# A change to a kernel

A Trainium2 kernel in raw Bass for eight cores. Each change is traced through the code before it is run; then its result is given, and at the end why.

## The inputs

From the reference program:

~~~python
D_MODEL = 1024
BATCH = 1
SEQ = 1024
DEPTH = 1
CONV_CH = D_MODEL
CONV_WIDTH = 31
HEAD_DIM = 128
HEADS_PER_GROUP = 4
ATTN_GROUPS = ((128, 1), (512, 4), (2048, 16))
N_GROUPS = len(ATTN_GROUPS)
N_ATTN_HEADS = HEADS_PER_GROUP * N_GROUPS
ATTN_WIDTH = N_ATTN_HEADS * HEAD_DIM
ATTN_OUT_WIDTH = HEADS_PER_GROUP * HEAD_DIM
BLOCK = 128
D_FF = 2816
EPS = 1e-6
IN_WIDTH = 2 * CONV_CH + 3 * ATTN_WIDTH + 2 * D_MODEL
kernel_name = "hybrid_conformer_dilated_attn_block"
_drawn_inputs = setup_inputs
def setup_inputs(seed: int = 0) -> dict:
    key = jax.random.key(seed)
    ks = jax.random.split(key, 24)
    def w(k, shape, fan_in):
        return jax.random.normal(k, shape, jnp.float32) * (fan_in ** -0.5)
    def gain(k, shape):
        return 1.0 + 0.02 * jax.random.normal(k, shape, jnp.float32)
    def small(k, shape):
        return 0.02 * jax.random.normal(k, shape, jnp.float32)
    Lr = DEPTH
    return {
        "x": jax.random.normal(ks[0], (BATCH, SEQ, D_MODEL), jnp.float32),
        "ffn1_norm": gain(ks[1], (Lr, D_MODEL)),
        "ffn1_w_gate": w(ks[2], (Lr, D_MODEL, D_FF), D_MODEL),
        "ffn1_w_up": w(ks[3], (Lr, D_MODEL, D_FF), D_MODEL),
        "ffn1_w_down": w(ks[4], (Lr, D_FF, D_MODEL), D_FF),
        "mix_norm": gain(ks[5], (Lr, D_MODEL)),
        "w_in": w(ks[6], (Lr, D_MODEL, IN_WIDTH), D_MODEL),
        "conv_dw_kernel": w(ks[7], (Lr, CONV_WIDTH, CONV_CH), CONV_WIDTH),
        "conv_dw_bias": small(ks[8], (Lr, CONV_CH)),
        "conv_ln_gain": gain(ks[9], (Lr, CONV_CH)),
        "conv_ln_bias": small(ks[10], (Lr, CONV_CH)),
        "conv_w_out": w(ks[11], (Lr, CONV_CH, D_MODEL), CONV_CH),
        "attn_w_out": w(ks[12], (Lr, ATTN_OUT_WIDTH, D_MODEL), ATTN_OUT_WIDTH),
        "w_o": w(ks[13], (Lr, D_MODEL, D_MODEL), D_MODEL),
        "ffn2_norm": gain(ks[14], (Lr, D_MODEL)),
        "ffn2_w_gate": w(ks[15], (Lr, D_MODEL, D_FF), D_MODEL),
        "ffn2_w_up": w(ks[16], (Lr, D_MODEL, D_FF), D_MODEL),
        "ffn2_w_down": w(ks[17], (Lr, D_FF, D_MODEL), D_FF),
        "final_norm": gain(ks[18], (D_MODEL,)),
    }
def setup_inputs(seed=0):
    import zlib
    import numpy as np
    out = dict(_drawn_inputs(seed))
    spreads = {}
    factors = {'ffn1_norm': 6.014,
     'mix_norm': 6.257,
     'conv_dw_bias': 34.26,
     'conv_ln_gain': 172.755,
     'conv_ln_bias': 177.68,
     'ffn2_norm': 28.902,
     'final_norm': 24.284}
    for name, (base, spread) in spreads.items():
        noise = np.random.default_rng([zlib.crc32(name.encode()), seed]).standard_normal(out[name].shape)
        drawn = base * np.exp(spread * noise) if base else spread * noise
        out[name] = __import__('jax').numpy.asarray(drawn.astype(out[name].dtype))
    for name, factor in factors.items():
        out[name] = (out[name] * factor).astype(out[name].dtype)
    return out
~~~

## The kernel

This version passes the check below. Parts that the changes do not touch are left out, as marked.

~~~python
from contextlib import ExitStack
import numpy as np
import concourse.bass as bass
from concourse import mybir
F32 = mybir.dt.float32
F32R = mybir.dt.float32r
ALU = mybir.AluOpType
ACT = mybir.ActivationFunctionType
AXX = mybir.AxisListType.X
CORES = 8
P = 128
SEQ = 1024
D_MODEL = 1024
KT = D_MODEL // P
D_FF = 2816
FT = D_FF // P
TAPS = 31
# ... lines 18 to 26 left out
TOKENS = 704
# ... lines 28 to 41 left out
FIRST_TILE = tuple(sum(CHUNKS[:c]) for c in range(len(CHUNKS)))
GRANULE = 512
# ... lines 44 to 49 left out
    for _i in range(_n):
# ... lines 51 to 61 left out
N_LOADS = len(LOADS)
LANDED = []
for _d, (_, _w) in enumerate(LOADS):
    _n = 32 if _w == STAGE else 16
    LANDED.append(_n + (LANDED[_d - 2] if _d >= 2 else 0))
F_OPS = []
for _d, (_g, _w) in enumerate(LOADS):
    _down = [_c for _c in range(len(CHUNKS)) if _d - D_DOWN[_c] in (0, 1)]
    _wide = CHUNKS[_down[0]] * P if _down else GRANULE
    _at = 0 if _w == STAGE else 3
    _first = 0
    while _first < _w:
# ... lines 74 to 76 left out
        F_OPS.append((_d, _at + _first, _g + _first, _n, _wide))
# ... lines 78 to 100 left out
for _n in range(len(FF2) + 1):
    if _n < len(FF2):
        S_UP2.append(_take(KT if FF2[_n] == 512 else KT // 2))
    if _n >= 1:
        S_DOWN2.append(_take(FF2[_n - 1] // P))
N_SLABS = _next
N_DMAS = N_SLABS // 2
SLAB = 1024
# ... lines 109 to 115 left out
for _d in range(N_DMAS):
# ... lines 117 to 120 left out
    _free.append(_slot)
    _before = [_e for _e in range(_d) if SLOT[_e] == _slot]
    SLOT.append(_slot)
    LAST_IN_SLOT.append(_before[-1] if _before else None)
    LOAD_NUMBER.append(len(_before) + 1)
# ... lines 126 to 144 stand in the diff
        BANK_USES.append(BANK_USES[-8])
    B_DOWN.append(len(BANK_USES))
    for _j in range(KT):
        BANK_USES += [("down", KT * _c + _j)] * 2
BANK_FROM = len(BANK_USES) % 8
N_DOWN1 = KT * len(CHUNKS)
# ... lines 151 to 157 stand in the diff
        def sem(name):
            return ctx.enter_context(nc.semaphore(name))
# ... lines 160 to 166 stand in the diff
        slopes = alloc("slopes", [P, N_SLOPES])
        eps = alloc("eps", [P, 1])
        scores_odd = alloc("scores_odd", [P, KEYS])
        rstd = scores_odd[:, 0:TOKENS]
# ... lines 171 to 176 left out
        row_sq = alloc("row_sq", [P, 2, 2])
        row_rstd = alloc("row_rstd", [P, 2])
        with ExitStack() as model:
            h_hi = alloc("h_hi", [P, KT, TOKENS], F32R, model)
# ... lines 181 to 186 stand in the diff
            a_hi = alloc("a_hi", [P, SLOTS, P], F32R, attention)
            a_lo = alloc("a_lo", [P, SLOTS, P], F32R, attention)
            n_hi = alloc("n_hi", [P, KT, P], F32R, attention)
            n_lo = alloc("n_lo", [P, KT, P], F32R, attention)
            late_raw = alloc("late_raw", [P, 2, 2 * SLAB], F32, attention)
            alloc("attention_rest", [P, 2 * KT * TOKENS - KEYS - 2 * D_MODEL - 2 * SLOTS * P - 2 * KT * P - 4 * SLAB], F32,
# ... lines 193 to 197 left out
        with ExitStack() as second:
            last_raw = alloc("last_raw", [P, 3, 2 * SLAB], F32, second)
            alloc("attention_place", [P, 2 * KT * TOKENS - 6 * SLAB], F32, second)
            f2_hi = alloc("f2_hi", [P, FT, P], F32R, second)
            f2_lo = alloc("f2_lo", [P, FT, P], F32R, second)
            alloc("x_own_place", [P, sum(BLOCKS) * SLOTS * P + D_MODEL - 2 * FT * P], F32, second)
# ... lines 204 to 210 stand in the diff
            gbuf, hid = squares2[:, 0], squares2[:, 1]
# ... lines 212 to 217 stand in the diff
                y_square = alloc("y_square", [P, KT, P], F32, squares)
            alloc("z_place", [P, KT, 2, CONV_EACH], F32, mixer)
            with ExitStack() as gating:
                u_gate = alloc("u_gate", [P, 2, 2 * CONV_EACH], F32, gating)
                u_val = alloc("u_val", [P, 2, 2 * CONV_EACH], F32, gating)
            with ExitStack() as queries:
                q_tok = alloc("q_tok", [P, 2, SLOTS * P], F32, queries)
            scores_even = alloc("scores_even", [P, KEYS], F32, mixer)
            s_buf = (scores_even, scores_odd)
            ln_rstd = alloc("ln_rstd", [P, P], F32, mixer)
            k_t = [alloc(f"k_t{g}", [P, SLOTS, BLOCKS[g] * P], F32, mixer) for g in range(GROUPS)]
            q_t = [alloc(f"q_t{g}", [P, SLOTS, P], F32, mixer) for g in range(GROUPS)]
# ... lines 230 to 235 stand in the diff
            sq_row = alloc("sq_row", [P, 512], F32, last)
            alloc("ln_place", [P, 2 * KT * 2 * CONV_EACH // 2 + KEYS + P - 3 * D_MODEL - 512], F32, last)
            key_raw = alloc("key_raw", [P, 2, 2 * SLAB], F32, last)
            m_lo = alloc("m_lo", [P, KT, P], F32R, last)
            x2 = alloc("x2", [P, D_MODEL], F32, last)
            h2_hi = alloc("h2_hi", [P, KT, P], F32R, last)
            h2_lo = alloc("h2_lo", [P, KT, P], F32R, last)
            g2 = alloc("g2", [P, 2, 512], F32, last)
        ps = ctx.enter_context(nc.psum_tensor("ps", [P, 8, 512], F32))
        def pair(b):
            return ps[:, b % 8:b % 8 + 2, 0:PART]
# ... lines 247 to 250 left out
        def parts(ap):
            return ap.rearrange("p (h t) -> p h t", h=2)
        def conv_columns(ap):
            return ap[:, NEAR:TOKENS].rearrange("p (s j) -> p s j", s=2)[:, :, CONV_FROM:NEAR_EACH]
# ... lines 255 to 268 left out
        first_landed = [sem(f"first_landed{i}") for i in range(3)]
        taps_loaded, first_added = sem("taps_loaded"), sem("first_added")
        load_landed = [sem(f"load_landed{i}") for i in range(2)]
# ... lines 272 to 275 left out
            sem("w_made"))
        first_act, second_act = sem("first_act"), sem("second_act")
        normed, t1_made, t3_made, t2_made, t4_made = (
# ... lines 279 to 285 stand in the diff
        prep_rounded, prep_ready = sem("prep_rounded"), sem("prep_ready")
        squared, square_added = sem("squared"), sem("square_added")
        mean_ready, rooted, rstd_ready = sem("mean_ready"), sem("rooted"), sem("rstd_ready")
        gate_ready, gate_scaled, gate_act, gate_weighted = (
            sem("gate_ready"), sem("gate_scaled"), sem("gate_act"), sem("gate_weighted"))
        up_ready, hid_made, f_rounded, f_ready = sem("up_ready"), sem("hid_made"), sem("f_rounded"), sem("f_ready")
# ... lines 292 to 322 left out
        def flat(ap):
            return ap.rearrange("p a b -> p (a b)")
        def raw_slot(d):
            n = SLOT[d]
            if n < N_RAW:
                return flat(raw[:, 4 * n:4 * n + 4, :])
# ... lines 329 to 337 left out
        def ring_slab(w, s):
            at = (G_END + 2 * s) % RING
            return flat(w[:, at:at + 2, :])
        def staged(d, first, n, wide=GRANULE):
            at = STAGE * (d % 2) + first
            return raw[:, at:at + n, 0:wide]
        def ringed(w, g, n, wide=GRANULE):
            return w[:, g % RING:g % RING + n, 0:wide]
        def spare(d):
            return flat(staged(d, 0, 3))[:, 0:4 * PART].rearrange("p (k t) -> p k t", k=4)
        first_part, second_part = slice(0, PART), slice(PART, TOKENS)
# ... lines 349 to 359 left out
        row_temp = squares2[:, :, :].rearrange("p a (h t) -> p (a h) t", h=2)
        def form_temp(n):
            if n == FORM_B11:
                return row_temp
            return spare({FORM_T1: 0, FORM_T3: 1, FORM_T2: 0, FORM_B21: 1, FORM_T4: 0, FORM_B22: 1}[n])
        block = ctx.enter_context(nc.Block())
# ... lines 366 to 373 stand in the diff
                if d < len(X_BEFORE):
# ... lines 375 to 381 stand in the diff
                    if d == D_TILE[PLAIN]:
                        sp.wait_ge(form_ready, FORM_T4 + 1)
                    elif d == D_TILE[PLAIN] + 1:
                        sp.wait_ge(form_ready, FORM_B22 + 1)
                    sp.dma_start(flat(staged(d, 1, 1)), w_slabs[d][:, 0:GRANULE]).then_inc(load_landed[d % 2], 16)
                    sp.dma_start(flat(staged(d, 4, 3)), w_slabs[d][:, GRANULE:4 * GRANULE]).then_inc(load_landed[d % 2], 16)
                else:
                    sp.dma_start(flat(staged(d, 3, 4)), w_slabs[d]).then_inc(load_landed[d % 2], 16)
                if d == 4:
                    sp.dma_start(slopes[:, :], slopes_in).then_inc(slopes_loaded, 16)
            for d in range(N_DMAS):
                if d < N_RAW:
                    sp.wait_ge(granule_split, sum(LOADS[min(N_LOADS - 2 + d, N_LOADS - 1)]))
                else:
                    if d == EXTRA_FROM[0]:
                        sp.wait_ge(v_ready, sum(BLOCKS))
                    if d == EXTRA_FROM[1]:
                        sp.wait_ge(scores_ready, SLOTS * GROUPS)
                    if d == EXTRA_FROM[2]:
                        sp.wait_ge(n_ready, 1)
                    if d == EXTRA_FROM[3]:
                        sp.wait_ge(yc_gated, 4)
                        sp.wait_ge(ya_gated, 2)
                    if LAST_IN_SLOT[d] is not None:
                        sp.wait_ge(slab_split, 2 * LAST_IN_SLOT[d] + 2)
                sp.dma_start(raw_slot(d), w_slabs[N_LOADS + d]).then_inc(slab_loaded[SLOT[d]], 16)
                if d == 2 * N_RAW:
                    sp.wait_ge(product_ready, 7 * (FT - PLAIN))
                    sp.dma_start(dist[:, :], dists).then_inc(dist_loaded, 16)
            for h in range(2):
                sp.wait_ge(final_made[h], 1)
                sp.dma_start(out[:, h * 512:(h + 1) * 512], mix[:, h * 512:(h + 1) * 512]).then_inc(out_stored, 16)
            sp.wait_ge(out_stored, 32)
# ... lines 415 to 421 stand in the diff
                    pool.wait_ge(mean_ready, 1)
                    pool.wait_ge(w_made, FT - PLAIN)
                    p.tensor_copy(acc[:, :], squares2[:, i % 2]).then_inc(square_added, 1)
                else:
                    pool.wait_ge(square_added, i)
                    p.tensor_tensor(acc[:, :], acc[:, :], squares2[:, i % 2], ALU.add).then_inc(square_added, 1)
# ... lines 428 to 432 left out
            for i in range(KT):
                pool.wait_ge(u_gated, i + 1)
                pool.wait_ge(u_scaled, 2 * i + 2)
                p.tensor_tensor(z[:, i].rearrange("p s j -> p (s j)"), u_val[:, i % 2], u_gate[:, i % 2],
                                ALU.mult).then_inc(z_made, 1)
            pool.wait_ge(o_ready, SLOTS)
            pool.wait_ge(gates_ready, 4)
            pool.dma_start(gain_row[:, :], final_gain.to_broadcast([P, D_MODEL])).then_inc(gain_loaded, 16)
        @block.tensor
        def _(pe):
# ... lines 443 to 452 left out
            def wait_bank(b):
                if b >= 8:
                    what, n = BANK_USES[b - 8]
                    freed = {"gate": gate_scaled, "up": hid_made, "down": down_added, "mean": rooted, "P6": u2_made,
                             "P1": first_gate, "P7": u3_made, "P5": w_made, "P4": c21_made}[what]
                    pe.wait_ge(freed, n + 1)
            def both_parts(b, g, k, moving, start, stop):
                hi, lo = w_hi[:, g % RING, cols(k)], w_lo[:, g % RING, cols(k)]
                m_hi, m_lo = moving
                dst = [pair(b)[:, h] for h in range(2)]
# ... lines 463 to 471 left out
            def statistics(n, dst):
                pe.wait_ge(const_loaded, 16)
                pe.wait_ge(square_added if n else first_added, KT)
                for h in range(2):
                    end = pe.matmul(dst(h), mean_ones, acc[:, cols(h, PART)], start=True, stop=True)
                return end
            for k in range(KT):
# ... lines 479 to 481 left out
                for part, start in ((w_hi, k == 0), (w_lo, False)):
                    for w in range(2):
                        for h in range(2):
                            pe.matmul(pair(B_TILE[0] + 2 * w)[:, h], part[:, g, cols(2 * w + k % 2)],
                                      h_hi[:, k, cols(h, PART)], start=start, stop=False)
                pe.wait_ge(prep_ready, k + 1)
                for w, done in enumerate((gate_ready, up_ready)):
                    for h in range(2):
                        end = pe.matmul(pair(B_TILE[0] + 2 * w)[:, h], w_hi[:, g, cols(2 * w + k % 2)],
# ... lines 491 to 502 stand in the diff
                        if k % 4 == 0:
                            first.then_inc(granule_used, 4 if g == 4 else 1)
                    end.then_inc(done, 1)
# ... lines 506 to 517 left out
            def seven_products(i):
                g, b, n = G_TILE[i], B_TILE[i], i - PLAIN
# ... lines 520 to 535 left out
            def down_part(c, j, first_f, end_f):
                n, b, g = CHUNKS[c], B_DOWN[c] + 2 * j, G_DOWN[c] + j
                if first_f == 0:
                    wait_bank(b)
                    if BANK_USES[b - 8] != BANK_USES[b - 7]:
# ... lines 541 to 584 left out
            end.then_inc(mean_ready, 1)
# ... lines 586 to 778 left out
            for n, (j, half) in enumerate(WO_ORDER):
# ... lines 780 to 797 left out
                elif j == 2:
                    turn_residual(0)
            def hidden_chunk(n):
# ... lines 801 to 804 left out
                for k in range(KT):
# ... lines 806 to 812 left out
                    elif k == (4 if n == 1 else 0):
# ... lines 814 to 854 left out
                if n + 2 < len(FF2):
                    hidden_chunk(n + 2)
            last_down_chunk(len(FF2) - 1)
# ... lines 858 to 868 stand in the diff
                    d, at, first, n, wide = F_OPS[ops_done[0]]
                    if d == 0 and at < 6:
                        act.wait_ge(first_landed[at - 3], 16)
                    else:
                        act.wait_ge(load_landed[d % 2], LANDED[d])
                    if LOADS[d][1] == STAGE:
                        made = 2 if at < 2 else 1 if at < 4 else 0 if at < 6 else 3
                        if made:
                            act.wait_ge(sums_made, 3 * (D_TILE.index(d) - PLAIN) + made)
                    if first + n > RING:
                        act.wait_ge(granule_used, first + n - RING)
                    a.activation(ringed(w_hi, first, n, wide), staged(d, at, n, wide), ACT.Copy).then_inc(granule_rounded, n)
                    ops_done[0] += 1
            def split_until(n):
                split_to(G_END)
# ... lines 884 to 889 left out
                        act.wait_ge(granule_used, G_END + 2 * s + 2 - RING)
                    a.activation(ring_slab(w_hi, s), raw_slab(s), ACT.Copy).then_inc(slab_rounded, 1)
                    done[0] = s + 1
# ... lines 893 to 908 stand in the diff
            a.activation(parts(rstd[:, :]), pair(B_TILE[0] + 4), ACT.Sqrt, bias=eps[:, :]).then_inc(rooted, 1)
            def round_form(n):
                a.activation(form_hi(n), form_temp(n), ACT.Copy).then_inc(form_rounded, 1)
            def round_hidden1(i):
                act.wait_ge(hid_made, i + 1)
                a.activation(f_hi[:, i - FIRST_TILE[chunk_of(i)]], hid, ACT.Copy).then_inc(f_rounded, 1)
            def chunk_of(i):
                return max(c for c in range(len(CHUNKS)) if FIRST_TILE[c] <= i)
            def second_gate(i):
                act.wait_ge(w_made, i - PLAIN + 1)
                a.activation(gbuf[:, second_part], gbuf[:, second_part], ACT.Silu).then_inc(second_act, 1)
            for i in range(PLAIN):
                split_to(G_TILE[i] + RING)
                act.wait_ge(gate_scaled, i + 1)
                a.activation(gbuf, gbuf, ACT.Silu).then_inc(gate_act, 1)
# ... lines 924 to 926 left out
                split_to(G_TILE[i] + 2 + RING)
# ... lines 928 to 941 left out
            for c, n in enumerate(CHUNKS):
                for i in range(max(PLAIN, FIRST_TILE[c]), FIRST_TILE[c] + n):
                    if i > FIRST_TILE[c]:
                        second_gate(i - 1)
                    split_to(G_TILE[i] + STAGE + 2)
                    if i > FIRST_TILE[c]:
                        round_hidden1(i - 1)
                    split_to(G_TILE[i] + STAGE + 4)
                    act.wait_ge(product_ready, 7 * (i - PLAIN) + 2)
                    act.wait_ge(hid_made, i)
                    a.activation(gbuf[:, first_part], part_bank(B_TILE[i] + 1), ACT.Copy).then_inc(p1_kept, 1)
                    split_to(G_TILE[i] + STAGE + 6)
                    split_to(G_TILE[i] + STAGE + 7)
                    act.wait_ge(first_gate, i - PLAIN + 1)
                    a.activation(gbuf[:, first_part], gbuf[:, first_part], ACT.Silu).then_inc(first_act, 1)
                if c:
                    second_gate(FIRST_TILE[c] + n - 1)
                    split_to(G_DOWN[c] + KT)
                    round_hidden1(FIRST_TILE[c] + n - 1)
                for j in range(KT):
                    split_to(G_DOWN[c] + j + RING)
                    if c == len(CHUNKS) - 1:
                        act.wait_ge(down_added, KT * c + j + 1)
                        square(1, j)
                        split_until((j + 1) // 2 + 1)
            at_slab(S_V[2][1])
            act.wait_ge(mean_ready, 2)
# ... lines 969 to 1058 left out
            a.activation(y_square[:, :, :], y[:, :, :], ACT.Square).then_inc(y_squared, 1)
# ... lines 1060 to 1070 left out
            for i in range(KT):
                a.activation(y[:, i, :], y[:, i, :], ACT.Silu, scale=vec[:, V_LNG + i:V_LNG + i + 1],
                             bias=vec[:, V_LNB + i:V_LNB + i + 1]).then_inc(y_act, 1)
# ... lines 1074 to 1086 left out
            for j in range(4):
                at_slab(S_WO + WO_LAST[j + 1] if j < 3 else S_UP2[0] + 2)
                act.wait_ge(x2_turned, j + 1)
                for k in (2 * j, 2 * j + 1):
                    a.activation(h2_hi[:, k, :], quarter(TURN_BANK[j])[:, k % 2 * P:k % 2 * P + P], ACT.Copy,
                                 scale=vec[:, V_NORM2 + k:V_NORM2 + k + 1]).then_inc(h2_rounded, 1)
            def row_norm(n, made, per_half):
                for h in range(2):
# ... lines 1095 to 1097 left out
                    a.activation(sq_row[:, :], x2[:, h * 512:(h + 1) * 512], ACT.Square,
# ... lines 1099 to 1135 left out
        def _(dve):
# ... lines 1137 to 1139 left out
            def split_to(g):
                while ops_done[0] < len(F_OPS) and F_OPS[ops_done[0]][2] < g:
                    d, at, first, n, wide = F_OPS[ops_done[0]]
                    dve.wait_ge(granule_rounded, first + n)
                    v.tensor_tensor(ringed(w_lo, first, n, wide), staged(d, at, n, wide),
                                    ringed(w_hi, first, n, wide).bitcast(F32), ALU.subtract).then_inc(granule_split, n)
                    ops_done[0] += 1
            def split_until(n):
                split_to(G_END)
# ... lines 1149 to 1155 left out
            def prep(n, d, gain):
                g = vec[:, gain + d:gain + d + 1]
                if n:
                    v.tensor_scalar(h_hi[:, d], x_t[:, d], g, None, ALU.mult).then_inc(prep_rounded, 1)
# ... lines 1160 to 1179 stand in the diff
            dve.wait_ge(rstd_ready, 1)
            def normalise(dst, k0, n, part):
                for k in range(n):
                    v.scalar_tensor_tensor(dst[:, k], x_t[:, k0 + k, part], vec[:, V_NORM1 + k0 + k:V_NORM1 + k0 + k + 1],
                                           rstd[:, part], ALU.mult, ALU.mult).then_inc(normed, 1)
# ... lines 1185 to 1187 left out
            def second_half_forms(k0):
# ... lines 1189 to 1191 left out
                k = slice(k0, k0 + 2)
                dve.wait_ge(normed, 8 + k0 + 2)
                v.tensor_tensor(spare(1)[:, k], spare(1)[:, k], half_sum, ALU.subtract).then_inc(t3_made, 1)
                v.tensor_tensor(spare(0)[:, k], half_sum, spare(0)[:, k], ALU.add).then_inc(t2_made, 1)
# ... lines 1196 to 1203 stand in the diff
                dve.wait_ge(gate_act, i + 1)
                v.tensor_tensor(gbuf, gbuf, rstd[:, :], ALU.mult).then_inc(gate_weighted, 1)
                if i == 1:
                    dve.wait_ge(normed, 8)
                    v.tensor_tensor(spare(0), spare(0), spare(1), ALU.subtract).then_inc(t1_made, 1)
                if i == 2:
                    second_half_forms(0)
                    second_half_forms(2)
                if i == 3:
                    normalise(spare(1), 4, 4, first_part)
# ... lines 1214 to 1220 stand in the diff
                    rest_of_form(FORM_T1)
                if i == 2:
                    rest_of_form(FORM_T3)
# ... lines 1224 to 1228 left out
                v.tensor_tensor(f_lo[:, i], hid, f_hi[:, i].bitcast(F32), ALU.subtract).then_inc(f_ready, 1)
# ... lines 1230 to 1233 left out
            def first_sums(i):
                d = D_TILE[i]
                dve.wait_ge(load_landed[d % 2], LANDED[d])
                at = STAGE * (d % 2)
                v.tensor_tensor(staged(d, 2, 2), raw[:, at + 1:at + 5:3, :],
                                staged(d, 6, 1).broadcast_to([P, 2, GRANULE]), ALU.add).then_inc(sums_made, 1)
            def second_sum(i):
                d = D_TILE[i]
                dve.wait_ge(sums_made, 3 * (i - PLAIN) + 1)
                v.tensor_tensor(staged(d, 0, 1), staged(d, 3, 1), staged(d, 1, 1), ALU.add).then_inc(sums_made, 1)
            def third_sum(i):
                d = D_TILE[i]
                dve.wait_ge(sums_made, 3 * (i - PLAIN) + 2)
                v.tensor_tensor(staged(d, 6, 1), staged(d, 0, 1), staged(d, 5, 1), ALU.add).then_inc(sums_made, 1)
            def second_gate(i):
                n, b = i - PLAIN, B_TILE[i]
                dve.wait_ge(product_ready, 7 * n + 7)
                dve.wait_ge(t5_made, n + 1)
                v.tensor_tensor(gbuf[:, second_part], part_bank(b + 3), gbuf[:, second_part], ALU.add).then_inc(w_made, 1)
            def make_hidden(i):
# ... lines 1254 to 1257 left out
                v.tensor_tensor(hid, hid, gbuf, ALU.mult).then_inc(hid_made, 1)
            def rest_of_hidden1(i, f):
                dve.wait_ge(f_rounded, i + 1)
                v.tensor_tensor(f_lo[:, f], hid, f_hi[:, f].bitcast(F32), ALU.subtract).then_inc(f_ready, 1)
            for c, n in enumerate(CHUNKS):
                for i in range(max(PLAIN, FIRST_TILE[c]), FIRST_TILE[c] + n):
                    g, b, u = G_TILE[i], B_TILE[i], i - PLAIN
# ... lines 1265 to 1267 left out
                    split_to(g + STAGE)
                    if i > FIRST_TILE[c]:
                        make_hidden(i - 1)
                    split_to(g + STAGE + 2)
                    dve.wait_ge(p1_kept, u + 1)
                    v.tensor_tensor(half_sum[:, 0], part_bank(b), gbuf[:, first_part], ALU.subtract).then_inc(u2_made, 1)
                    if i > FIRST_TILE[c]:
                        rest_of_hidden1(i - 1, i - 1 - FIRST_TILE[c])
                    split_to(g + STAGE + 4)
                    dve.wait_ge(product_ready, 7 * u + 3)
                    dve.wait_ge(u2_made, u + 1)
                    v.tensor_tensor(half_sum[:, 1], half_sum[:, 0], part_bank(b + 2), ALU.add).then_inc(u3_made, 1)
                    split_to(g + STAGE + 6)
                    dve.wait_ge(product_ready, 7 * u + 4)
                    dve.wait_ge(u3_made, u + 1)
                    v.tensor_tensor(hid[:, second_part], half_sum[:, 1], part_bank(b + 3), ALU.subtract).then_inc(c22_made, 1)
                    v.tensor_tensor(gbuf[:, second_part], part_bank(b + 3), half_sum[:, 0],
# ... lines 1285 to 1288 left out
                    v.tensor_tensor(hid[:, first_part], half_sum[:, 1], part_bank(b + 4), ALU.add).then_inc(c21_made, 1)
# ... lines 1290 to 1293 left out
                    v.tensor_tensor(gbuf[:, first_part], part_bank(b + 1), gbuf[:, first_part],
                                    ALU.add).then_inc(first_gate, 1)
                last = FIRST_TILE[c] + n - 1
                following = CHUNKS[c + 1] if c + 1 < len(CHUNKS) else 0
                if c:
                    second_gate(last)
                    split_to(G_DOWN[c] + KT)
                    make_hidden(last)
                for j in range(KT):
                    if c and j == 0:
                        if following:
                            first_sums(last + 1)
                        rest_of_hidden1(last, n - 1)
                    if following and j == (0 if c else 3):
                        if not c:
                            first_sums(last + 1)
                        second_sum(last + 1)
                        third_sum(last + 1)
                    if following and j == (4 if c else 5):
                        first_sums(last + 2)
                        second_sum(last + 2)
                        third_sum(last + 2)
                    split_to(G_DOWN[c] + (j + RING if c or j >= 3 else KT))
# ... lines 1317 to 1319 left out
                    v.scalar_tensor_tensor(parts(x_t[:, j]), pair(B_DOWN[c] + 2 * j), 0.5, parts(x_t[:, j]), ALU.mult,
                                           ALU.add).then_inc(down_added, 1)
# ... lines 1322 to 1336 left out
            v.tensor_scalar(half_rstd[:, :], tok_rstd[:, OWN_BLOCK:OWN_BLOCK + 1], 0.5, None, ALU.mult).then_inc(half_made, 1)
            conv_done = [0]
            def conv_steps(count):
                for n in range(conv_done[0], min(conv_done[0] + count, CONV_STEPS)):
                    i = 2 * (n // (2 * TAPS)) + n % 2
# ... lines 1342 to 1348 stand in the diff
                        dve.wait_ge(z_made, i + 2)
                    if n >= 2:
                        dve.wait_ge(conv_step, n - 1)
                    if o == 0:
                        v.tensor_scalar(y[:, i, :], src, k, vec[:, V_DWB + i:V_DWB + i + 1], ALU.mult,
                                        ALU.add).then_inc(conv_step, 1)
                    else:
                        v.scalar_tensor_tensor(y[:, i, :], src, k, y[:, i, :], ALU.mult, ALU.add).then_inc(conv_step, 1)
# ... lines 1357 to 1359 left out
            for i in range(KT):
                at_slab(S_U + 2 * i)
                for w, dst in enumerate((u_gate, u_val)):
# ... lines 1363 to 1367 left out
                    v.tensor_tensor(two(dst[:, i % 2]), two(bank(U_BANK[i % 2][w])[:, 0:2 * CONV_EACH]),
                                    conv_columns(rstd[:, :]), ALU.mult).then_inc(u_scaled, 1)
# ... lines 1370 to 1373 left out
            def keep_keys(g, m):
                (lo, hi), n = SPAN[g], (2 - g) * SLOTS + m
                dve.wait_ge(k_ready, n + 1)
                v.tensor_tensor(k_t[g][:, m, :], bank(4 + K_UNIT + n)[:, 0:hi - lo], rstd[:, lo:hi],
                                ALU.mult).then_inc(k_made, 1)
# ... lines 1379 to 1386 left out
            dve.wait_ge(slopes_loaded, 16)
            dve.wait_ge(dist_loaded, 16)
            def soften(m):
                for g in range(GROUPS):
# ... lines 1391 to 1393 left out
                    v.scalar_tensor_tensor(s_buf[m % 2][:, at], dist[:, at], slopes[:, n:n + 1],
                                           bank(SCORE_BANKS[m][g])[:, 0:BLOCKS[g] * P], ALU.mult,
                                           ALU.add).then_inc(biased, 1)
# ... lines 1397 to 1399 left out
                v.tensor_scalar(neg_max[:, m:m + 1], denom[:, m:m + 1], -SCALE, None, ALU.mult).then_inc(max_negated, 1)
# ... lines 1401 to 1442 left out
            v.tensor_tensor(y[:, :, :], y[:, :, :], over_tiles(ln_rstd[:, :]), ALU.mult).then_inc(y_scaled, 1)
# ... lines 1444 to 1450 left out
            for h in range(2):
# ... lines 1452 to 1454 left out
                v.scalar_tensor_tensor(mix_a[:, at], gates[:, 1, at], 1.0, bank(YA_BANKS[h]), ALU.add,
                                       ALU.mult).then_inc(ya_gated, 1)
# ... lines 1457 to 1460 left out
            for j in range(4):
# ... lines 1462 to 1465 left out
                v.scalar_tensor_tensor(mix[:, at], gates[:, 0, at], 1.0, quarter(YC_BANK[j]), ALU.add,
                                       ALU.mult).then_inc(yc_gated, 1)
                dve.wait_ge(ya_gated, j // 2 + 1)
                dve.wait_ge(yc_gated, j + 1)
                v.tensor_tensor(mix[:, at], mix[:, at], mix_a[:, at], ALU.add).then_inc(mixed, 1)
# ... lines 1471 to 1474 left out
            def rest_of_h2(j):
                dve.wait_ge(h2_rounded, 2 * j + 2)
                for k in (2 * j, 2 * j + 1):
                    v.scalar_tensor_tensor(h2_lo[:, k, :], quarter(TURN_BANK[j])[:, k % 2 * P:k % 2 * P + P],
                                           vec[:, V_NORM2 + k:V_NORM2 + k + 1], h2_hi[:, k, :].bitcast(F32),
                                           ALU.mult, ALU.subtract).then_inc(h2_ready, 1)
            for j in range(5):
                if j < 4:
# ... lines 1483 to 1485 left out
                    v.scalar_tensor_tensor(x2[:, at], quarter(WO_BANK[j]), 0.5, x_own[:, at], ALU.mult,
                                           ALU.add).then_inc(x2_made, 1)
# ... lines 1488 to 1490 left out
            def row_factor(n):
                dve.wait_ge(row_squared, 2 * n + 2)
                v.tensor_tensor(row_sq[:, n, 0:1], row_sq[:, n, 0:1], row_sq[:, n, 1:2], ALU.add).then_inc(row_summed, 1)
# ... lines 1494 to 1498 left out
            def weigh_hidden(n):
# ... lines 1500 to 1503 left out
                v.scalar_tensor_tensor(f2[:, n % 2, 0:FF2[n]], bank(HIDDEN_BANKS[n % 2][1])[:, 0:FF2[n]], row_rstd[:, 0:1],
                                       g2[:, n % 2, 0:FF2[n]], ALU.mult, ALU.mult).then_inc(f2_made, 1)
# ... lines 1506 to 1522 left out
            for h in range(2):
                at = slice(h * 512, (h + 1) * 512)
                dve.wait_ge(down2_ready, h + 1)
                v.scalar_tensor_tensor(x2[:, at], bank(DOWN_BANKS[h]), 0.5, x2[:, at], ALU.mult, ALU.add).then_inc(x3_made, 1)
            dve.wait_ge(gain_loaded, 16)
            for h in range(2):
                at = slice(h * 512, (h + 1) * 512)
                dve.wait_ge(x3_made, h + 1)
                v.tensor_tensor(mix[:, at], x2[:, at], gain_row[:, at], ALU.mult).then_inc(gained, 1)
# ... lines 1532 to 1534 left out
            v.tensor_scalar(mix[:, 512:1024], mix[:, 512:1024], row_rstd[:, 1:2], None, ALU.mult).then_inc(final_made[1], 1)
def _shape_constants():
    consts = np.zeros((P, N_CONST), np.float32)
# ... lines 1538 to 1550 left out
def _distances(core):
    tokens = _column_tokens(core)
    query = tokens[OWN:OWN + P, None]
    cols = []
    for g, (lo, hi) in enumerate(SPAN):
        key = tokens[None, lo:hi]
        back = query - key
        steps = back // DILATION[g]
        valid = (key >= 0) & (back >= 0) & (back % DILATION[g] == 0) & (steps <= P)
        cols.append(np.where(valid, steps, MASKED))
    return np.concatenate(cols, axis=1).astype(np.float32)
def _columns(w, first):
    return w[:, first:first + P].reshape(KT, P, P).transpose(1, 0, 2).reshape(P, SLAB)
def _loads(t):
    gate, up, down = (t[n][0] for n in ("ffn1_w_gate", "ffn1_w_up", "ffn1_w_down"))
    for c, n in enumerate(CHUNKS):
# ... lines 1567 to 1578 left out
        yield padded[:, 0:4].reshape(P, 2 * SLAB)
        yield padded[:, 4:8].reshape(P, 2 * SLAB)
def _slabs(t):
# ... lines 1582 to 1585 left out
    def pairs_of_rows(first):
        rows = w_in[:, first:first + 512].reshape(4, 2, P, 512)
        for j in range(4):
            yield rows[j].transpose(1, 0, 2).reshape(P, SLAB)
# ... lines 1590 to 1611 left out
    rows = t["conv_w_out"][0].reshape(2, 4, P, 4, 256)
    for j in range(4):
        for half in range(2):
            yield rows[half, :, :, j].transpose(1, 0, 2).reshape(P, SLAB)
    rows = t["w_o"][0].reshape(2, 4, P, 4, 256)
    for j, half in WO_ORDER:
        yield rows[half, :, :, j].transpose(1, 0, 2).reshape(P, SLAB)
    gate, up, down = (t[n][0] for n in ("ffn2_w_gate", "ffn2_w_up", "ffn2_w_down"))
    for n in range(len(FF2) + 1):
        if n < len(FF2):
            first, wide = 512 * n, FF2[n]
            both = np.stack([w[:, first:first + wide].reshape(KT, P, wide) for w in (gate, up)], axis=2)
            per = SLAB // (2 * wide)
            both = both.reshape(KT // per, per, P, 2 * wide)
            for s in range(KT // per):
                yield both[s].transpose(1, 0, 2).reshape(P, SLAB)
# ... lines 1628 to 1631 left out
def kernel(**inputs):
    import concourse.bacc as _bacc
    from concourse.bass_utils import run_bass_kernel_spmd as _run
    t = {name: np.asarray(a) for name, a in inputs.items()}
    w_slabs = np.zeros((N_LOADS + N_DMAS, P, 2 * SLAB), np.float32)
    for d, load in enumerate(_loads(t)):
        w_slabs[d] = load
    for s, slab in enumerate(_slabs(t)):
        w_slabs[N_LOADS + s // 2, :, s % 2 * SLAB:(s % 2 + 1) * SLAB] = slab
    feature_cols = [t[n].reshape(KT, P).T for n in
                    ("ffn1_norm", "mix_norm", "ffn2_norm", "conv_ln_gain", "conv_ln_bias", "conv_dw_bias")]
    taps = t["conv_dw_kernel"][0].reshape(TAPS, KT, P).transpose(2, 1, 0).reshape(P, KT * TAPS)
# ... lines 1644 to 1650 stand in the diff
    }
    in_maps = []
    for core in range(CORES):
        x_cols = np.zeros((D_MODEL, TOKENS), np.float32)
# ... lines 1655 to 1663 stand in the diff
    r = _run(nc, in_maps, core_ids=list(range(CORES)))
    result = np.empty((1, SEQ, D_MODEL), np.float32)
    for core in range(CORES):
        first = WINDOW * (core // 2) + core % 2
        result[0, first:first + WINDOW:2] = r.results[core]["out_rows"]
    return result
~~~

## The check

Each version is built for the chip and then run in the instruction-level simulator with its race detector on. The run must end, and the outputs must be finite and agree with the reference within bounds. A version can fail by a data race, a semaphore race, a deadlock, NaN or inf, wrong values, a read of memory that it has not written, or a refusal by the build. The simulator fills memory that was never written with NaN and refuses most reads of bytes that still belong to an earlier tile.

## Change 1, to the kernel above

~~~diff
--- before.py
+++ after.py
@@ -126,19 +126,24 @@
 N_SLOTS = N_RAW + sum(len(_slots) for _slots in EXTRA_SLOTS)
 X_BEFORE = (0, 4, 6, 7)
 V_NORM1, V_MIX, V_NORM2, V_LNG, V_LNB, V_DWB = range(0, 48, 8)
-V_TAPS = 48
-N_VEC = V_TAPS + KT * TAPS
+N_VEC = 48
 C_IDENT, C_MEAN = 0, P
 N_CONST = 2 * P
 N_SLOPES = SLOTS * GROUPS
-BANK_USES, B_TILE, B_DOWN = [], [], []
+BANK_USES, B_TILE, B_UP, B_DOWN = [], [], [], []
 for _c, _n in enumerate(CHUNKS):
     for _i in range(FIRST_TILE[_c], FIRST_TILE[_c] + _n):
         B_TILE.append(len(BANK_USES))
         if _i < PLAIN:
-            BANK_USES += [("gate", _i)] * 2 + [("up", _i)] * 2
+            BANK_USES += [("gate", _i)] * 2
+            if _i == 1:
+                BANK_USES += BANK_USES[-8:-4]
+            B_UP.append(len(BANK_USES))
+            BANK_USES += [("up", _i)] * 2
             if _i == 0:
                 BANK_USES += [("mean", 0)] * 2
+            elif _i == 1:
+                BANK_USES += BANK_USES[-8:-6]
         else:
             BANK_USES += [(_what, _i - PLAIN) for _what in ("P6", "P1", "P7", "P5", "P4")]
     if len(BANK_USES) % 2:
@@ -151,7 +156,7 @@
 FORM_T1, FORM_T3, FORM_T2, FORM_B21, FORM_T4, FORM_B11, FORM_B22 = range(7)
 UNITS = [("q", 1), ("q", 2), ("q_t", 1), ("q", 3), ("q_t", 2), ("q_t", 3)] + [("k", _n + 1) for _n in range(SLOTS * GROUPS)]
 Q_UNIT, Q_T_UNIT, K_UNIT = (0, 1, 3), (2, 4, 5), 6
-def build_block(nc, x_in, w_slabs, vecs, consts, slopes_in, dists, final_gain, out):
+def build_block(nc, first_in, x_in, w_slabs, taps_in, consts, slopes_in, dists, final_gain, out):
     with ExitStack() as ctx:
         def alloc(name, shape, dt=F32, scope=ctx):
             return scope.enter_context(nc.sbuf_tensor(name, shape, dt))
@@ -160,7 +165,7 @@
         raw = alloc("raw", [P, 2 * STAGE, GRANULE])
         w_hi = alloc("w_hi", [P, RING, GRANULE], F32R)
         w_lo = alloc("w_lo", [P, RING, GRANULE], F32R)
-        vec = alloc("vec", [P, N_VEC])
+        taps = alloc("taps", [P, KT * TAPS])
         const = alloc("const", [P, N_CONST])
         ident = const[:, C_IDENT:C_IDENT + P]
         mean_ones = const[:, C_MEAN:C_MEAN + P]
@@ -181,6 +186,9 @@
             h_lo = alloc("h_lo", [P, KT, TOKENS], F32R, model)
             t_hi = alloc("t_hi", [P, 3, 4, PART], F32R, model)
             t_lo = alloc("t_lo", [P, 3, 4, PART], F32R, model)
+        with ExitStack() as opening:
+            alloc("h_first", [P, 2 * KT * TOKENS], F32, opening)
+            squares1 = alloc("squares1", [P, KT, TOKENS], F32, opening)
         with ExitStack() as attention:
             p_t = alloc("p_t", [P, KEYS], F32, attention)
             gates = alloc("gates", [P, 2, D_MODEL], F32, attention)
@@ -204,7 +212,10 @@
             later_raw = alloc("later_raw", [P, 2 * SLAB], F32, second)
         alloc("h_place", [P, 2 * KT * TOKENS + 24 * PART])
         with ExitStack() as ffn1:
-            x_t = alloc("x_t", [P, KT, TOKENS], F32, ffn1)
+            x_and_norms = alloc("x_and_norms", [P, N_VEC + KT * TOKENS], F32, ffn1)
+            vec = x_and_norms[:, 0:N_VEC]
+            x_t = x_and_norms[:, N_VEC:].rearrange("p (k t) -> p k t", k=KT)
+            first_load = x_and_norms[:, 0:N_VEC + TOKENS]
             f_hi = alloc("f_hi", [P, max(CHUNKS), TOKENS], F32R, ffn1)
             f_lo = alloc("f_lo", [P, max(CHUNKS), TOKENS], F32R, ffn1)
             squares2 = alloc("squares2", [P, 2, TOKENS], F32, ffn1)
@@ -212,6 +223,7 @@
             acc = alloc("acc", [P, TOKENS], F32, ffn1)
             half_sum = acc[:, :].rearrange("p (h t) -> p h t", h=2)
         with ExitStack() as mixer:
+            alloc("norms_place", [P, N_VEC], F32, mixer)
             with ExitStack() as convolution:
                 z = alloc("z", [P, KT, 2, CONV_EACH], F32, convolution)
             with ExitStack() as squares:
@@ -230,6 +242,7 @@
             own_hi = alloc("own_hi", [P, KT, P], F32R, mixer)
             own_lo = alloc("own_lo", [P, KT, P], F32R, mixer)
         with ExitStack() as last:
+            alloc("norms_kept", [P, N_VEC], F32, last)
             mix_a = alloc("mix_a", [P, D_MODEL], F32, last)
             mix = alloc("mix", [P, D_MODEL], F32, last)
             m_hi = alloc("m_hi", [P, KT, P], F32R, last)
@@ -279,7 +292,7 @@
             sem("normed"), sem("t1_made"), sem("t3_made"), sem("t2_made"), sem("t4_made"))
         form_rounded, form_ready = sem("form_rounded"), sem("form_ready")
         slab_rounded, slab_split, slab_used = sem("slab_rounded"), sem("slab_split"), sem("slab_used")
-        vec_loaded, const_loaded, slopes_loaded = sem("vec_loaded"), sem("const_loaded"), sem("slopes_loaded")
+        const_loaded, slopes_loaded = sem("const_loaded"), sem("slopes_loaded")
         dist_loaded, gain_loaded = sem("dist_loaded"), sem("gain_loaded")
         eps_made, table_loaded = sem("eps_made"), sem("table_loaded")
         x_loaded = [sem(f"x_loaded{d}") for d in range(KT)]
@@ -366,8 +379,9 @@
         @block.sync
         def _(sp):
             for i in range(4):
-                sp.dma_start(flat(staged(0, 3 + i, 1)), w_slabs[0][:, i * GRANULE:(i + 1) * GRANULE]).then_inc(
-                    first_landed[i] if i < 3 else load_landed[0], 16)
+                if i < 2:
+                    sp.dma_start(flat(staged(0, 3 + i, 1)), w_slabs[0][:, i * GRANULE:(i + 1) * GRANULE]).then_inc(
+                        first_landed[i], 16)
                 d = 2 * i + 1
                 sp.dma_start(x_t[:, d], x_in[d]).then_inc(x_loaded[d], 16)
             for d in range(1, N_LOADS):
@@ -375,7 +389,7 @@
                     sp.wait_ge(x_loaded[X_BEFORE[d]], 16)
                 if d == 2:
                     sp.dma_start(const[:, :], consts).then_inc(const_loaded, 16)
-                    sp.dma_start(vec[:, V_TAPS:N_VEC], vecs[:, V_TAPS:N_VEC]).then_inc(taps_loaded, 16)
+                    sp.dma_start(taps[:, :], taps_in).then_inc(taps_loaded, 16)
                 if d >= 2:
                     sp.wait_ge(granule_split, sum(LOADS[d - 2]))
                 if LOADS[d][1] == STAGE:
@@ -415,7 +429,6 @@
         @block.gpsimd
         def _(pool):
             p = nc.gpsimd
-            pool.dma_start(vec[:, 0:V_TAPS], vecs[:, 0:V_TAPS]).then_inc(vec_loaded, 16)
             for i in range(KT):
                 pool.wait_ge(squared, KT + i + 1)
                 if i == 0:
@@ -491,12 +504,13 @@
                                         h_lo[:, k, cols(h, PART)], start=False, stop=k == KT - 1)
                     if k == KT - 1:
                         end.then_inc(done, 1)
-            statistics(0, lambda h: pair(B_TILE[0] + 4)[:, h]).then_inc(mean_ready, 1)
             def plain_tile(i):
                 for w, done in enumerate((gate_ready, up_ready)):
-                    b = B_TILE[i] + 2 * w
+                    b = B_UP[i] if w else B_TILE[i]
                     wait_bank(b)
                     for k in range(KT):
+                        if i == 1 and w == 0 and k == 2:
+                            statistics(0, lambda h: pair(B_TILE[0] + 4)[:, h]).then_inc(mean_ready, 1)
                         g = G_TILE[i] + 2 * w + k // 4
                         pe.wait_ge(granule_split, g + 1)
                         first, end = both_parts(b, g, k % 4, (h_hi[:, k], h_lo[:, k]), k == 0, k == KT - 1)
@@ -858,11 +872,15 @@
         @block.scalar
         def _(act):
             a = nc.scalar
-            act.dma_start(x_t[:, 0], x_in[0]).then_inc(x_loaded[0], 16)
+            act.dma_start(first_load, first_in).then_inc(x_loaded[0], 16)
             act.wait_ge(eps_made, 1)
             a.activation(row_rstd[:, 0:1], eps[:, :], ACT.Copy).then_inc(table_loaded, 1)
             for d in range(2, KT, 2):
                 act.dma_start(x_t[:, d], x_in[d]).then_inc(x_loaded[d], 16)
+                if d < KT - 2:
+                    i = d // 2 + 1
+                    act.dma_start(flat(staged(0, 3 + i, 1)), w_slabs[0][:, i * GRANULE:(i + 1) * GRANULE]).then_inc(
+                        first_landed[i] if i < 3 else load_landed[0], 16)
             done, ops_done = [0], [0]
             def split_to(g):
                 while ops_done[0] < len(F_OPS) and F_OPS[ops_done[0]][2] < g:
@@ -893,16 +911,24 @@
             def at_slab(s):
                 split_until(s + N_W)
             def square(n, i):
-                if i >= 2:
-                    act.wait_ge(square_added if n else first_added, i - 1)
-                a.activation(squares2[:, i % 2], x_t[:, i], ACT.Square).then_inc(squared, 1)
+                if n and i >= 2:
+                    act.wait_ge(square_added, i - 1)
+                a.activation(squares2[:, i % 2] if n else squares1[:, i], x_t[:, i], ACT.Square).then_inc(squared, 1)
             split_to(1)
-            act.wait_ge(vec_loaded, 16)
             for d in range(KT):
+                if d in (2, 6):
+                    split_to(2 if d == 2 else 4)
                 act.wait_ge(x_loaded[d], 16)
                 a.activation(h_hi[:, d], x_t[:, d], ACT.Copy,
                              scale=vec[:, V_NORM1 + d:V_NORM1 + d + 1]).then_inc(prep_rounded, 1)
-                split_to(min(d + 2, 4))
+                if d == 2:
+                    square(0, 0)
+                    square(0, 1)
+                elif d == 3:
+                    split_to(3)
+                    square(0, 2)
+                    square(0, 3)
+            for d in range(4, KT):
                 square(0, d)
             split_to(RING)
             act.wait_ge(mean_ready, 1)
@@ -1160,20 +1186,29 @@
                 dve.wait_ge(prep_rounded, KT * n + d + 1)
                 v.scalar_tensor_tensor(h_lo[:, d], x_t[:, d], g, h_hi[:, d].bitcast(F32), ALU.mult,
                                        ALU.subtract).then_inc(prep_ready, 1)
+            def add_square(d):
+                dve.wait_ge(squared, d + 1)
+                if d == 1:
+                    v.tensor_tensor(acc[:, :], squares1[:, 0], squares1[:, 1], ALU.add).then_inc(first_added, 2)
+                else:
+                    dve.wait_ge(first_added, d)
+                    v.tensor_tensor(acc[:, :], acc[:, :], squares1[:, d], ALU.add).then_inc(first_added, 1)
             split_to(1)
             for d in range(KT):
+                if d in (2, 6):
+                    split_to(2 if d == 2 else 4)
                 dve.wait_ge(x_loaded[d], 16)
-                if d == 0:
-                    dve.wait_ge(vec_loaded, 16)
                 prep(0, d, V_NORM1)
-                split_to(min(d + 2, 4))
-                if d == 1:
-                    dve.wait_ge(squared, 2)
-                    v.tensor_tensor(acc[:, :], squares2[:, 0], squares2[:, 1], ALU.add).then_inc(first_added, 2)
-                elif d:
-                    dve.wait_ge(squared, d + 1)
-                    dve.wait_ge(first_added, d)
-                    v.tensor_tensor(acc[:, :], acc[:, :], squares2[:, d % 2], ALU.add).then_inc(first_added, 1)
+                if d == 2:
+                    add_square(1)
+                elif d == 3:
+                    split_to(3)
+                    add_square(2)
+                    add_square(3)
+            for d in (4, 5, 6):
+                add_square(d)
+            split_to(6)
+            add_square(7)
             split_to(RING)
             dve.wait_ge(rooted, 1)
             v.reciprocal(rstd[:, :], rstd[:, :]).then_inc(rstd_ready, 1)
@@ -1196,8 +1231,6 @@
             for i in range(PLAIN):
                 split_to(G_TILE[i] + RING)
                 dve.wait_ge(gate_ready, i + 1)
-                if i == 0:
-                    dve.wait_ge(first_added, KT)
                 v.tensor_tensor(parts(gbuf), pair(B_TILE[i]), parts(rstd[:, :]), ALU.mult).then_inc(gate_scaled, 1)
                 if i == 1:
                     normalise(spare(1), 0, 4, second_part)
@@ -1214,7 +1247,7 @@
                 split_to(G_TILE[i] + 2 + RING)
                 dve.wait_ge(up_ready, i + 1)
                 dve.wait_ge(gate_weighted, i + 1)
-                v.tensor_tensor(parts(hid), pair(B_TILE[i] + 2), parts(gbuf), ALU.mult).then_inc(hid_made, 1)
+                v.tensor_tensor(parts(hid), pair(B_UP[i]), parts(gbuf), ALU.mult).then_inc(hid_made, 1)
                 if i == 0:
                     normalise(spare(0), 0, 4, first_part)
                 if i == 1:
@@ -1342,7 +1375,7 @@
                     o = n % (2 * TAPS) // 2
                     at = (TAPS + 1) // 2 - o // 2
                     src = z[:, i, o % 2, at:at + P]
-                    k = vec[:, V_TAPS + i * TAPS + TAPS - 1 - o:V_TAPS + i * TAPS + TAPS - o]
+                    k = taps[:, i * TAPS + TAPS - 1 - o:i * TAPS + TAPS - o]
                     if n == 0:
                         dve.wait_ge(taps_loaded, 16)
                     if n % (2 * TAPS) == 0:
@@ -1644,7 +1677,7 @@
     consts, slope_cols = _shape_constants()
     shared = {
         "w_slabs": w_slabs,
-        "vecs": np.ascontiguousarray(np.concatenate(feature_cols + [taps], axis=1)),
+        "taps_in": np.ascontiguousarray(taps),
         "consts": consts,
         "slopes_in": slope_cols,
         "final_gain": np.ascontiguousarray(t["final_norm"].reshape(1, D_MODEL)),
@@ -1655,9 +1688,10 @@
         for col, token in enumerate(_column_tokens(core)):
             if token >= 0:
                 x_cols[:, col] = t["x"][0, token]
-        in_maps.append({"x_in": x_cols.reshape(KT, P, TOKENS), "dists": _distances(core), **shared})
+        x_cols = x_cols.reshape(KT, P, TOKENS)
+        in_maps.append({"first_in": np.concatenate(feature_cols + [x_cols[0]], axis=1), "x_in": x_cols, "dists": _distances(core), **shared})
     nc = _bacc.Bacc("TRN2", target_bir_lowering=False, num_devices=CORES)
-    names = ("x_in", "w_slabs", "vecs", "consts", "slopes_in", "dists", "final_gain")
+    names = ("first_in", "x_in", "w_slabs", "taps_in", "consts", "slopes_in", "dists", "final_gain")
     args = [nc.dram_tensor(n, in_maps[0][n].shape, F32, kind="ExternalInput").ap() for n in names]
     out = nc.dram_tensor("out_rows", (P, D_MODEL), F32, kind="ExternalOutput").ap()
     build_block(nc, *args, out)
~~~

### Trace

1. Hunks in order.
 - `vec` shrinks to 48 columns, and a `B_UP` list and extra `BANK_USES` entries appear for tile 1.
 - The signature gains `first_in` and `taps_in`; `taps` [P, 248] replaces `vec`.
 - `squares1` [P, 8, 704] is added in a scope `opening`.
 - `x_and_norms` holds `vec` and `x_t`; 48-column holders start `mixer` and `last`.
 - `vec_loaded` is removed.
 - Granules 2 and 3 of load 0 move from the SP queue to the ACT queue.
 - The Pool DMA of `vec` is removed.
 - The mean matmul moves into tile 1's gate product at k = 2.
 - ACT and DVE reorder the opening splits, squares and adds; a `first_added` wait at `i == 0` is dropped.
 - `hid` reads `B_UP`, convolution reads `taps`, and the host builds `first_in`.

2. PSUM numbering by hand. Tile 0: gate 0,1; up 2,3; mean 4,5. Tile 1: gate 6,7. The length is then 8, so `BANK_USES[-8:-4]` copies entries 0..3 into 8..11. `B_UP[1]` is 12, so up 1 uses banks 4,5. The length is 14, and `BANK_USES[-8:-6]` copies entries 6,7 (gate 1) into 14,15.
 Tile 2: gate at 16 (banks 0,1), waiting on entry 8 = gate 0; up at 18 (banks 2,3), waiting on entry 10 = up 0. Tile 3: gate at 20 (banks 4,5), waiting on entry 12 = up 1; up at 22 (banks 6,7), waiting on entry 14 = gate 1. Every copied entry names the bank's true last user.

3. Later numbering moves by six. That is even, so `pair(b)` still takes an even start and never crosses bank 7. `BANK_FROM = len(BANK_USES) % 8` follows the new length. The definition of `bank` is left out, so its rotation cannot be checked line by line. No printed line uses a fixed number for banks that moved.

4. Does the mean in the middle of gate 1 damage the open accumulation? The mean writes `pair(B_TILE[0] + 4)`, banks 4,5; gate 1 is open in 6,7. The Trainium skill's PSUM page says that a first matmul clears written bits only over its own 2 KiB bank and quadrants, so gate 1's k = 0,1 sums survive. Banks 4,5 have had no earlier use. Up 1 in those banks runs `wait_bank(12)`: entry 4 is ("mean", 0), hence `rooted` >= 1, raised by the Sqrt that reads both. No collision and no overwrite.

5. Can that placement deadlock? PE at tile 1, k = 0 needs granule 4 split (`granule_split` >= 5); k = 2 then needs `first_added` = 8. ACT's squares 4..7 with n = 0 wait for nothing; ACT then runs `split_to(RING)`. DVE adds 4,5,6, runs `split_to(6)`, then adds 7. Granule 4 is rounded by ACT after its squares and split by DVE before add 7. PE's k = 0 releases `granule_used` by 4 before it reaches the mean, so a split that reaches past the ring can be served. ACT waits `mean_ready` only after `split_to(RING)`, as before. Up 1 waits `rooted`, which needs none of up 1. The chain runs forward only.

6. Opening loops. ACT: `split_to(1)`; d = 0,1 rounded; at d = 2 `split_to(2)`, round, squares 0 and 1; at d = 3 round, `split_to(3)`, squares 2,3; d = 6 `split_to(4)`. DVE mirrors this: d = 2 adds 1 after `squared` >= 2; d = 3 adds 2,3 after `squared` >= 3 and 4.
 `first_added` counts: 2 after d = 1; add 2 waits 2 and gives 3; add 7 waits 7 and gives 8. PE's printed body uses two k per granule of tile 0, so k = 2, 4 and 6 need granules 1, 2 and 3. Both loops provide them before or beside those k. Lines 479 to 481 with PE's own wait are left out.

7. The moved DMAs. SP sends granules 0,1 with `first_landed[0]`, `[1]`. ACT at d = 2 has i = 3 - 1 = 2, raising `first_landed[2]`; at d = 4 i = 3, raising `load_landed[0]`; d = 6 fails `d < KT - 2`. All four granules land once.
 Can load 2 also meet the `load_landed[0]` wait of 16? SP at d = 2 waits `granule_split` >= 4 first, and granule 3 is split only after ACT's wait on 16. The order holds, and it also protects the raw bytes at stage 6. ACT issues these DMAs before any wait that depends on them. SP's `X_BEFORE[1]` wait needs x tile 4, which ACT issues after only `eps_made`.

8. Does `squares1` collide with `t_hi` and `t_lo`? It starts after 11264 words, at `t_hi`, and covers 5632: all 4224 of `t_hi` and the first 1408 of `t_lo`. `opening` ends at 16896, inside `h_place`'s 19712. The forms are rounded from results such as `t1_made`, which DVE makes after waiting `rooted`. `rooted` follows `mean_ready`, which follows `first_added` = 8, the completion of the last read of `squares1`. That chain closes it across ACT and DVE.

9. The dropped `dve.wait_ge(first_added, KT)` guarded `gbuf`, which aliases `squares2`. In the first pass squares now go to `squares1`, so `gbuf` has no earlier reader. `acc` now stays live until the later mean: its next writers are DVE forms after `rooted` and Pool's copy after `pool.wait_ge(mean_ready, 1)`. Both follow the PE read.
 The second pass keeps `if n and i >= 2`, guarding the two `squares2` slots through `square_added`.

10. `vec` bytes. `first_load` spans 48 + 704 = 752 columns; the host's `first_in` concatenates six [128, 8] blocks and `x_cols[0]` of [128, 704]. The block order matches `V_NORM1`..`V_DWB`. ACT and DVE both wait `x_loaded[0]` before the first scale or scalar, so the NaN question closes there.
 Later readers reach `V_LNG` and `V_NORM2` long after ffn1. `norms_place` and `norms_kept` keep the first 48 columns, and no line writes those names. All other ffn1, mixer and last addresses shift by the same 48, so their overlaps stay. Space: `vec` 296 becomes `taps` 248, and each overlay gains 48; the sum is unchanged.

11. Operands and names. `x_t` is a rearranged view, sliced as the views `rstd` and `half_sum` already are. Float32 at byte offset 192 meets the element alignment that the Trainium skill's SBUF page asks for. `vec` and `x_t` start at partition 0, so DVE inputs share a quadrant. `taps` indices drop the 48 offset, the host sends the matching [128, 248] array, and `taps_loaded` is still awaited at n = 0. The order of `names` equals the signature's.

12. Weighing. No fault was found in the printed lines. The riskiest access is the mean in banks 4,5 inside tile 1's gate, followed by up 1 in the same banks; `wait_bank(12)` on `rooted` closes it. Next is `squares1` over `t_hi`, closed by the chain through `mean_ready`. What remains open is left-out code that depends on `BANK_FROM`. The forecast is a pass.

Verdict before the run: it passes the check (chance of passing: 88 in 100).

### Result

The version passed the check.

## Why change 1 passed

A near version read memory that it had not written, or went out of bounds:

~~~text
RuntimeError: Attempt to read data for sbuf tensor x_t (id: 49) accessed memory that's potentially conflicting with
  - first_load (line 162, 
~~~

From that version to this one:

~~~diff
--- before.py
+++ after.py
@@ -212,9 +212,9 @@
             later_raw = alloc("later_raw", [P, 2 * SLAB], F32, second)
         alloc("h_place", [P, 2 * KT * TOKENS + 24 * PART])
-        with ExitStack() as loading:
-            first_load = alloc("first_load", [P, N_VEC + TOKENS], F32, loading)
-        vec = alloc("vec", [P, N_VEC])
         with ExitStack() as ffn1:
-            x_t = alloc("x_t", [P, KT, TOKENS], F32, ffn1)
+            x_and_norms = alloc("x_and_norms", [P, N_VEC + KT * TOKENS], F32, ffn1)
+            vec = x_and_norms[:, 0:N_VEC]
+            x_t = x_and_norms[:, N_VEC:].rearrange("p (k t) -> p k t", k=KT)
+            first_load = x_and_norms[:, 0:N_VEC + TOKENS]
             f_hi = alloc("f_hi", [P, max(CHUNKS), TOKENS], F32R, ffn1)
             f_lo = alloc("f_lo", [P, max(CHUNKS), TOKENS], F32R, ffn1)
@@ -224,4 +224,5 @@
             half_sum = acc[:, :].rearrange("p (h t) -> p h t", h=2)
         with ExitStack() as mixer:
+            alloc("norms_place", [P, N_VEC], F32, mixer)
             with ExitStack() as convolution:
                 z = alloc("z", [P, KT, 2, CONV_EACH], F32, convolution)
@@ -242,4 +243,5 @@
             own_lo = alloc("own_lo", [P, KT, P], F32R, mixer)
         with ExitStack() as last:
+            alloc("norms_kept", [P, N_VEC], F32, last)
             mix_a = alloc("mix_a", [P, D_MODEL], F32, last)
             mix = alloc("mix", [P, D_MODEL], F32, last)
@@ -871,5 +873,5 @@
         def _(act):
             a = nc.scalar
-            act.dma_start(first_load[:, :], first_in).then_inc(x_loaded[0], 16)
+            act.dma_start(first_load, first_in).then_inc(x_loaded[0], 16)
             act.wait_ge(eps_made, 1)
             a.activation(row_rstd[:, 0:1], eps[:, :], ACT.Copy).then_inc(table_loaded, 1)
~~~

The weak place is the first DMA, `act.dma_start(first_load, first_in)`, which fills the 48 columns of `vec` and x tile 0 in one transfer of 48 + 704 = 752 columns. What keeps it right is that `vec`, `x_t` and `first_load` are views of one allocation, `x_and_norms`. The bytes are therefore read under the tensor that wrote them.

The near version gave `first_load` a scope of its own, closed it, and allocated `vec` and `x_t` over the same place. The addresses lined up: `vec` on the first 48 columns, `x_t[:, 0]` on the next 704. But the DMA wrote as `first_load`, and the message refuses a read of `x_t` as "potentially conflicting with" `first_load`. The check states the same rule: most reads of bytes that still belong to an earlier tile are refused. The message, cut off as printed, names no instruction; the reader is likely ACT's rounding of tile 0 into `h_hi`.

Moving the norms into the `ffn1` scope creates a second need. `vec` is read long after that scope closes, so `norms_place` and `norms_kept` reserve the first 48 columns in `mixer` and `last`, and no printed line writes them. Leaving them out was not run.

On a chip. No chip run of this version is shown, and a pass in the simulator leaves that open.

The trace in hindsight. The forecast was right. Step 10 came nearest: it checks the 752 columns, the wait on `x_loaded[0]` and the two 48-column holders. It does not say that one tensor owns the bytes the DMA writes and the engines read, the point on which the near version failed. Step 12 ranks the mean in banks 4,5 as riskiest instead.

Step 7 is false in one expression: "i = 3 - 1 = 2". The code has `d // 2 + 1`, which is 1 + 1 = 2; the semaphore it names is still right. The bank, semaphore and overlay counts in the other steps recount correctly.

Steps 3, 6 and 8 rested partly on left-out lines. The pass settles, in the simulator, step 12's doubt about code that depends on `BANK_FROM`.

To carry over. When one DMA is made to fill what were two tensors, check that writer and readers use views of one allocation, not a closed scope's tensor at matching addresses, and that later scopes over that place leave any long-lived columns unwritten.
